# A change to a kernel

A Trainium2 kernel in Tile for eight cores. Each change is traced through the code before it is run; then its result is given, and at the end why.

## The inputs

From the reference program:

~~~python
D_MODEL = 2048
BATCH = 1
SEQ = 256
DEPTH = 1
ATT_HEAD_DIM = 64
ATT_Q_HEADS = 16
ATT_KV_HEADS = 4
ATT_GROUP = ATT_Q_HEADS // ATT_KV_HEADS
WINDOW = 128
ATT_BLOCK = WINDOW
ATT_WIDTH = ATT_Q_HEADS * ATT_HEAD_DIM
KV_WIDTH = ATT_KV_HEADS * ATT_HEAD_DIM
POOL_WINDOWS = (2, 4, 8, 16)
POOL_GROUPS = len(POOL_WINDOWS)
POOL_WIDTH = D_MODEL // 2
POOL_GROUP_DIM = POOL_WIDTH // POOL_GROUPS
D_INNER = D_MODEL
SSM_HEAD_DIM = 64
SSM_HEADS = D_INNER // SSM_HEAD_DIM
SSM_GROUPS = 4
HEADS_PER_GROUP = SSM_HEADS // SSM_GROUPS
D_STATE = 128
CONV_K = 4
CHUNK = 128
CONV_CH = D_INNER + 2 * SSM_GROUPS * D_STATE
N_BRANCH = 3
D_FF = -(-8 * D_MODEL // (3 * 256)) * 256
EPS = 1e-6
IN_WIDTHS = (ATT_WIDTH, KV_WIDTH, KV_WIDTH, POOL_WIDTH, D_INNER, CONV_CH, SSM_HEADS, N_BRANCH * D_MODEL)
IN_COLS = sum(IN_WIDTHS)
kernel_name = 'hybrid_gated_swa_pool_ssd_block'
_drawn_inputs = setup_float32
def setup_float32(seed: int = 0) -> dict:
    key = jax.random.key(0)
    ks = jax.random.split(key, 24)
    f32 = jnp.float32
    def nrm(k, shape, scale):
        return jax.random.normal(k, shape, f32) * scale
    dt0 = jnp.exp(jax.random.uniform(ks[6], (DEPTH, SSM_HEADS), f32, np.log(1e-3), np.log(1e-1)))
    dt_bias = dt0 + jnp.log(-jnp.expm1(-dt0))
    a_log = jnp.log(jax.random.uniform(ks[7], (DEPTH, SSM_HEADS), f32, 1.0, 16.0))
    return {
        'x': nrm(ks[0], (BATCH, SEQ, D_MODEL), 1.0),
        'ln1_w': 1.0 + nrm(ks[1], (DEPTH, D_MODEL), 0.05),
        'w_in': nrm(ks[2], (DEPTH, D_MODEL, IN_COLS), D_MODEL ** -0.5),
        'attn_sink': nrm(ks[3], (DEPTH, ATT_Q_HEADS), 0.5),
        'conv_w': nrm(ks[4], (DEPTH, CONV_K, CONV_CH), CONV_K ** -0.5),
        'conv_b': nrm(ks[5], (DEPTH, CONV_CH), 0.02),
        'dt_bias': dt_bias,
        'a_log': a_log,
        'd_skip': 1.0 + nrm(ks[8], (DEPTH, SSM_HEADS), 0.1),
        'ssm_norm_w': 1.0 + nrm(ks[9], (DEPTH, D_INNER), 0.05),
        'pool_w': nrm(ks[10], (DEPTH, POOL_GROUPS, POOL_GROUP_DIM, POOL_GROUP_DIM), POOL_GROUP_DIM ** -0.5),
        'pool_scale': 1.0 + nrm(ks[11], (DEPTH, POOL_WIDTH), 0.1),
        'w_attn_br': nrm(ks[12], (DEPTH, ATT_WIDTH, D_MODEL), ATT_WIDTH ** -0.5),
        'w_pool_br': nrm(ks[13], (DEPTH, POOL_WIDTH, D_MODEL), POOL_WIDTH ** -0.5),
        'w_ssm_br': nrm(ks[14], (DEPTH, D_INNER, D_MODEL), D_INNER ** -0.5),
        'w_out': nrm(ks[15], (DEPTH, D_MODEL, D_MODEL), D_MODEL ** -0.5),
        'ln2_w': 1.0 + nrm(ks[16], (DEPTH, D_MODEL), 0.05),
        'w_gate_up': nrm(ks[17], (DEPTH, D_MODEL, 2 * D_FF), D_MODEL ** -0.5),
        'w_down': nrm(ks[18], (DEPTH, D_FF, D_MODEL), D_FF ** -0.5),
        'final_w': 1.0 + nrm(ks[19], (D_MODEL,), 0.05),
    }
def setup_float32(seed=0):
    import zlib
    import numpy as np
    out = dict(_drawn_inputs(seed))
    spreads = {}
    factors = {'attn_sink': 8.0, 'conv_b': 4.188}
    for name, (base, spread) in spreads.items():
        noise = np.random.default_rng([zlib.crc32(name.encode()), seed]).standard_normal(out[name].shape)
        drawn = base * np.exp(spread * noise) if base else spread * noise
        out[name] = __import__('jax').numpy.asarray(drawn.astype(out[name].dtype))
    for name, factor in factors.items():
        out[name] = (out[name] * factor).astype(out[name].dtype)
    return out
def setup_inputs():
    return {k: jnp.asarray(v).astype(jnp.bfloat16) for k, v in setup_float32(0).items()}
~~~

## The kernel

This version passes the check below. Parts that the changes do not touch are left out, as marked.

~~~python
import numpy as np
import ml_dtypes
from concourse import mybir
import concourse.bass as bass
from concourse.replica_groups import PhysicalAddress, get_dma_mask_from_physical, logical_to_physical_core_id
ALL = ("core_a", "core_b", "hbm")
P = 128
BF = mybir.dt.bfloat16
F32 = mybir.dt.float32
ACTF = mybir.ActivationFunctionType
OP = mybir.AluOpType
EPS = 1e-6
NEG = -1e30
def input_shard_spec():
    return {
        "w_attn_br": (None, None, ALL),
        "w_pool_br": (None, None, ALL),
        "w_ssm_br": (None, None, ALL),
        "w_out": (None, None, ALL),
        "w_down": (None, None, ALL),
        "ln2_w": (None, ALL),
        "ssm_norm_w": (None, ALL),
# ... lines 23 to 44 left out
def kernel(tc, ins, outs):
    nc = tc.nc
    T = nc.tensor
    V = nc.vector
    A = nc.scalar
    G = nc.gpsimd
    S = nc.sync
# ... lines 52 to 55 left out
    pid = nc.sync.partition_id()
# ... lines 57 to 65 left out
    ):
        def ps(shape=(P, 512), dt=F32, tag="ps"):
            return pp.tile(list(shape), dt, name=tag, tag=tag, bufs=5 if tag == "ps" else 3)
        def wtile(name, cols, tag=None, k=16):
            return wp.tile([P, k, cols], BF, name=name, tag=tag or name)
        cst = cp.tile([P, 8 * P], BF, name="cst")
# ... lines 72 to 75 left out
        amask = cst[:, 512:896]
        ones = cst[:, 896:1024]
        A.dma_start(out=cst[:, 0:256], in_=ctab[:, :])
        vr1 = cp.tile([16, P], BF, name="vr1")
        G.dma_start(out=vr1[:], in_=ins["ln1_w"][0].rearrange("(k p) -> k p", p=P))
        sqd = cp.tile([P, 2], F32, name="sqd")
        V.memset(sqd[:, 0:1], 1.0)
        V.memset(ones, 1.0)
        epsc = cp.tile([P, 1], F32, name="epsc")
        V.memset(epsc[:], EPS)
        eps4 = cp.tile([P, 1], F32, name="eps4")
        V.memset(eps4[:], 4 * EPS)
        A.preload_act_table_set("natural_log_exp_and_others")
        zw = cp.tile([P, 256], BF, name="zw", tag="fw")
        V.memset(zw[:], 0.0)
        pairv = pidv // 2
        zs = cp.tile([P, 2], BF, name="zs")
        V.tensor_copy(zs[:], zw[:, ds(pairv * 2, 2)])
        pwm = ps((P, 256), tag="pj")
        def warm(n):
            for i in range(n):
                T.matmul(pwm[:], ones, zw[:], start=True, stop=True)
        warm(11)
        x_sb = kp.tile([P, 2, 2048], BF, name="x_sb", tag="big", bufs=1)
        xr_ = ins["x"][0].rearrange("(b p) d -> p b d", p=P)
        win = ins["w_in"][0].rearrange("(k p) c -> p k c", p=P)
        pair = pid // 2
        par = pid % 2
        def load(dst, src, pieces):
            k = src.shape[1]
            n = {4: 5, 2: 3 if k == 8 else 2}.get(pieces, pieces)
            cuts = [i * k // n for i in range(n + 1)]
            for a, b in zip(cuts, cuts[1:]):
                S.dma_start(out=dst[:, a:b, :], in_=src[:, a:b, :])
        def load_x(c):
            S.dma_start(out=x_sb[:, :, c * 512:(c + 1) * 512], in_=xr_[:, :, c * 512:(c + 1) * 512])
        w_xs = wtile("w_xs", 256, "s0")
        def load_xs(c):
            S.dma_start(out=w_xs[:, 4 * c:4 * c + 4, :], in_=win[:, 4 * c:4 * c + 4, ds(pid * 256 + 4608, 256)])
        load_x(0)
        load_x(1)
        load_xs(0)
        load_x(2)
        load_xs(1)
        load_x(3)
        load_xs(2)
        load_xs(3)
        zg = wtile("zg", 1024, "L")
        w_z = zg[:, :, 0:256]
        w_bc = wtile("w_bc", 128)
        w_dt = wtile("w_dt", 32, k=2)
        S.dma_start(out=w_dt[:], in_=ins["w_in"][0][ds(pid * 256, 256), 7680:7712].rearrange("(k p) c -> p k c", p=P))
        load(w_bc, win[:, :, ds(par * 512 + pair * 128 + 6656, 128)], 4)
        load(w_z, win[:, :, ds(pid * 256 + 2560, 256)], 4)
        w_f2 = wtile("w_f2", 320, "f2")
        load(w_f2[:, :, 0:64], win[:, :, ds(pair * 64 - par * 256 + 1280, 64)], 2)
        load(w_f2[:, :, 64:320], win[:, :, ds(pair * 256 - par * 1536 + 1536, 256)], 4)
        w_g = [zg[:, :, 256 * (i + 1):256 * (i + 2)] for i in range(3)]
        def load_g(br):
            load(w_g[br], win[:, :, ds(pid * 256 + (7712 + br * 2048), 256)], 4)
        load_g(0)
        load_g(1)
        hj = cp.tile([P, 8], BF, name="hj")
        wgu_ = ins["w_gate_up"][0].rearrange("(k p) c -> p k c", p=P)
        nhalf = cp.tile([P, 8], F32, name="nhalf")
        G.memset(nhalf[:], -0.5)
        vra = cp.tile([15, P], BF, name="vra")
        vrb = cp.tile([5, P], BF, name="vrb")
# ... lines 144 to 149 left out
        G.dma_start(out=vra[12:14, :], in_=cb_[0, ds(pidg * 256, 256)].rearrange("(j p) -> j p", p=P))
        G.dma_start(out=vra[8:12, :], in_=cw[:, ds(bcg_off, 128)])
        G.dma_start(out=vra[14:15, :], in_=cb_[:, ds(bcg_off, 128)])
        smalls = cp.tile([P, 14], BF, name="smalls")
        G.dma_start(out=smalls[:, 0:4], in_=ins["dt_bias"][0].partition_broadcast(P))
        G.dma_start(out=smalls[:, 4:8], in_=ins["a_log"][0].partition_broadcast(P))
        G.dma_start(out=smalls[:, 8:12], in_=ins["d_skip"][0].partition_broadcast(P))
        G.dma_start(out=smalls[:, 12:14], in_=ins["attn_sink"][0].partition_broadcast(P))
        G.dma_start(out=vrb[0:2, :], in_=ins["ssm_norm_w"][0].rearrange("(j p) -> j p", p=P))
        G.dma_start(out=vrb[2:4, :], in_=ins["ln2_w"][0].rearrange("(j p) -> j p", p=P))
        G.dma_start(out=vrb[4:5, :], in_=ins["pool_scale"][:, ds(pidg * 128, 128)])
        band = cp.tile([P, 384], BF, name="band")
        G.dma_start(out=band[:], in_=btab[ds(pidg, 1), :, :].rearrange("o p c -> (o p) c"))
        xr = kp.tile([P, 3, 260], BF, name="xr")
        G.memset(xr[:, :, 0:3], 0.0)
        def gbuf(name, shape, dt=BF):
            return cp.tile(shape, dt, name=name, tag=name)
        hT = cp.tile([P, 16, 256], BF, name="hT", tag="hT")
        BC = gbuf("BC", [P, 2, 256])
        ap_g = gbuf("ap_g", [P, 2, 8, 256])
        attg = ap_g[:, 0]
        pqx = gbuf("pqx", [P, 2, 512])
        dtg = gbuf("dtg", [P, 8, 8], F32)
        kvx = gbuf("kvx", [P, 2, 128])
        ymg = ap_g[:, 1]
        ssmg = gbuf("ssmg", [P, 8, 512])
        mrgg = gbuf("mrgg", [P, 2, 8, 2, 128])
        h2g = gbuf("h2g", [P, 2, 8, 2, 128])
        ssqg = gbuf("ssqg", [P, 8, 2], F32)
        sq2g = gbuf("sq2g", [P, 8, 2], F32)
        sq3g = gbuf("sq3g", [P, 2, 8], F32)
        shared = [BC[:], attg, pqx[:], kvx[:], dtg[:], ymg, ssmg[:], ssqg[:], *[g[:, th].rearrange("p r j t -> p r (j t)") for g in (mrgg, h2g) for th in range(2)], sq2g[:]]
        AGP = "R p f -> S p R f"
        with tc.collective(replica_groups=[list(range(8))], shared_outs=shared, sems=len(shared)) as cc:
            free_sems = list(cc.sems)
            def gather(dst, src):
                s = free_sems.pop(0)
                inc = cc.remote_dma_broadcast_einops(dst, src, remote_sem=s, repeat=AGP)
                cc.wait_inc(s, inc, acquire=[dst])
            def pair_exchange(dst, src):
                s = free_sems.pop(0)
                n = 0
                for arm in tc.SwitchCoreId([mybir.EngineType.Pool], n=128):
                    rank = arm.logical % 8
                    me = int(arm) % 128
                    n = 0
                    for r in (rank ^ 1, rank):
                        to = logical_to_physical_core_id(arm.logical - rank + r, arm.node_id_4)
                        pa = PhysicalAddress.from_phys(to, node_id=arm.node_id_4)
                        mask = get_dma_mask_from_physical(me, to)
                        n += mask.bit_count()
                        cc.remote_dma(dst[:, rank % 2], src, remote_sem=s, pid=pa.pnc, routing_id=pa.rid, dma_engine_mask=mask)
                cc.wait_inc(s, n, acquire=[dst])
            ss1 = kp.tile([P, 2, 4], F32, name="ss1")
            ln1c = cp.tile([P, 16], F32, name="ln1c")
            pxs = ps((P, 2, 256), tag="pj")
            def pair_mm(p, wt, k0, k1):
                for k in range(k0, k1):
                    for j in range(2):
                        T.matmul(p[:, j, :], wt[:, k, j * 128:(j + 1) * 128], hT[:, k, :], start=(k == 0 and j == 0), stop=(k == 15 and j == 1))
            def stats(c):
                cs = slice(c * 512, (c + 1) * 512)
                junka = kp.tile([P, 512], BF, name="junka", tag="j1")
                A.activation(junka[:], x_sb[:, 0, cs], ACTF.Square, accum_out=ss1[:, 0, c:c + 1])
                junkv = kp.tile([P, 512], BF, name="junkv", tag="j2")
                V.scalar_tensor_tensor(junkv[:], x_sb[:, 1, cs], 1.0, x_sb[:, 1, cs], OP.mult, OP.mult,
                                       accum_out=ss1[:, 1, c:c + 1])
            pts = {}
            def transp(c):
                pts[c] = [ps((P, 2, 256), BF) for _ in range(2)]
                for kk in range(4):
                    for b in range(2):
                        k = c * 4 + kk
                        T.transpose(pts[c][kk // 2][:, kk % 2, b * 128:(b + 1) * 128], x_sb[:, b, k * 128:(k + 1) * 128], ident)
            def evac(c):
                V.tensor_tensor(hT[:, c * 4:c * 4 + 2, :], pts[c][0][:], ln1c[:, c * 4:c * 4 + 2].unsqueeze(2).to_broadcast([P, 2, 256]), OP.mult)
                for kk in range(2, 4):
                    k = c * 4 + kk
                    A.activation(hT[:, k, :], pts[c][1][:, kk - 2, :], ACTF.Copy, scale=ln1c[:, k:k + 1])
            pv = ps((P, 64), BF, tag="pj")
            T.transpose(pv[:, 0:16], vr1[:], ident[0:16, 0:16])
# ... lines 231 to 243 left out
            hTo = kp.tile([P, 2, 256], BF, name="hTo")
# ... lines 245 to 252 left out
            dts = kp.tile([P, 8, 2, 4], F32, name="dts")
            A.copy(dts[:].rearrange("p r b h -> p b r h"), pdt[:].rearrange("p b (r h) -> p b r h", h=4))
            s_dt = free_sems.pop(0)
            inc = cc.remote_dma_broadcast_einops(dtg[:], dts[:].rearrange("p r b h -> p r (b h)"), remote_sem=s_dt, rearrange="R P S F -> S P R F")
            cc.wait_inc(s_dt, inc, acquire=[dtg[:]])
            pair_mm(pxs, w_xs, 12, 16)
            def diag_rows(name, r, n):
                hi = kp.tile([P, n, 128], BF, name=name + "h", tag="dgh")
                lo = kp.tile([P, n, 128], BF, name=name + "l", tag="dgl")
                for b in range(n):
                    V.tensor_scalar(hi[:, b, :], ident, r[:, b:b + 1], None, OP.mult)
                    V.scalar_tensor_tensor(lo[:, b, :], ident, r[:, b:b + 1], hi[:, b, :], OP.mult, OP.subtract)
                return hi, lo
            def bcast_rows(hi, lo):
                p = ps((P, 256))
                T.matmul(p[:], ones, hi[:], start=True, stop=False)
                T.matmul(p[:], ones, lo[:], start=False, stop=True)
                return p
            ms = kp.tile([P, 2], F32, name="ms")
            V.tensor_reduce(ms[:], ss1[:], mybir.AxisListType.X, OP.add)
            sd = kp.tile([P, 2], F32, name="sd")
            A.activation(sd[:], ms[:], ACTF.Ln, bias=epsc[:], scale=1.0 / 2048)
            rstd1 = kp.tile([P, 2], F32, name="rstd1")
# ... lines 276 to 279 left out
            pbc = ps((P, 256), tag="pj")
            def bc_mm(k0, k1):
                for k in range(k0, k1):
                    T.matmul(pbc[:], w_bc[:, k, :], hT[:, k, :], start=(k == 0), stop=(k == 15))
            bc_mm(0, 12)
            prb = bcast_rows(dh, dl)
            r1B = kp.tile([P, 256], F32, name="r1B")
            A.copy(r1B[:], prb[:])
            aexp = cp.tile([P, 4], F32, name="aexp")
# ... lines 289 to 291 left out
            pz = ps((P, 2, 256), tag="pj")
            pair_mm(pz, w_z, 0, 16)
            pwd = cp.tile([P, 1], F32, name="pwd")
# ... lines 295 to 300 left out
            vca = cp.tile([P, 16], F32, name="vca")
            V.tensor_copy(vca[:, 0:15], pva[:, 0:15])
            hv = cp.tile([P, 16], F32, name="hv")
            V.tensor_scalar(hv[:, 0:15], vca[:, 0:15], 0.5, None, OP.mult)
            def r1x(n):
                return r1B[:].unsqueeze(1).to_broadcast([P, n, 256])
            V.tensor_tensor(xr[:, 0:2, 3:259], pxs[:], r1x(2), OP.mult)
            V.tensor_tensor(xr[:, 2, 3:259], pbc[:], r1B[:], OP.mult)
            xcT = kp.tile([P, 3, 256], BF, name="xcT")
            accs, ths = {}, {}
            def conv_acc(i):
                acc = accs[i] = kp.tile([P, 256], F32, name="acc", tag=f"acc{i}")
                V.tensor_scalar(acc[:], xr[:, i, 0:256], hv[:, 4 * i:4 * i + 1], hv[:, 12 + i:13 + i], OP.mult, OP.add)
                for kk in range(1, 4):
                    V.scalar_tensor_tensor(acc[:], xr[:, i, kk:kk + 256], hv[:, 4 * i + kk:4 * i + kk + 1], acc[:], OP.mult, OP.add)
                th = ths[i] = kp.tile([P, 256], BF, name="thc", bufs=3)
                A.activation(th[:], acc[:], ACTF.Tanh)
            def conv_fin(i):
                V.scalar_tensor_tensor(xcT[:, i, :], ths[i][:], 1.0, accs[i][:], OP.add, OP.mult)
            pvb = ps((P, 64), BF)
            T.transpose(pvb[:, 0:5], vrb[:], ident[0:5, 0:5])
            kvm = kp.tile([P, 2, 64], BF, name="kvm")
            u_sb = kp.tile([P, 2, 256], BF, name="u_sb")
            pf = [ps((P, 320), tag="pj") for _ in range(2)]
# ... lines 325 to 332 left out
            dsum = kp.tile([P, 8], F32, name="dsum")
            V.tensor_reduce(dsum[:], dtg[:].rearrange("p r f -> p f r"), mybir.AxisListType.X, OP.add)
            dtr = kp.tile([P, 2, 4], F32, name="dtr")
            for b in range(2):
                V.scalar_tensor_tensor(dtr[:, b, :], dsum[:, 4 * b:4 * b + 4], rstd1[:, b:b + 1], smalls[:, 0:4], OP.mult, OP.add)
            ab = kp.tile([P, 8], F32, name="ab")
# ... lines 339 to 341 left out
            ex = kp.tile([P, 8], F32, name="ex")
            A.activation(ex[:], ab[:], ACTF.Exp, scale=-1.0)
            lg = kp.tile([P, 8], F32, name="lg")
# ... lines 345 to 348 left out
            zp = kp.tile([P, 2, 256], F32, name="zp")
            V.tensor_tensor(zp[:], pz[:], r1x(2), OP.mult)
            thz = kp.tile([P, 2, 256], BF, name="thz")
            A.activation(thz[:], zp[:], ACTF.Tanh, scale=0.5)
            dt_ = kp.tile([P, 2, 4], F32, name="dt_")
            V.scalar_tensor_tensor(dt_[:].rearrange("p b h -> p (b h)"), dtf, 0.0, lg[:], OP.max, OP.add)
            dta = kp.tile([P, 2, 4], BF, name="dta")
            for b in range(2):
                V.scalar_tensor_tensor(dta[:, b, :], dt_[:, b, :], -1.0, aexp[:], OP.mult, OP.mult)
            R = []
            for b, E in ((0, V), (1, G)):
                r = kp.tile([P, 4, 128], BF, name=f"R{b}", tag=f"R{b}")
# ... lines 361 to 370 left out
            zz = kp.tile([P, 2, 256], F32, name="zz", tag="f2z")
            V.scalar_tensor_tensor(zz[:], thz[:], 1.0, zp[:], OP.add, OP.mult)
            vcb = cp.tile([P, 12], F32, name="vcb")
            V.tensor_copy(vcb[:, 0:5], pvb[:, 0:5])
            dcol = cp.tile([P, 2], F32, name="dcol")
            V.tensor_copy(dcol[0:64, :], smalls[0:64, 8:12:2])
            V.tensor_copy(dcol[64:128, :], smalls[64:128, 9:12:2])
            nsk = cp.tile([P, 2, 2], F32, name="nsk")
            V.tensor_scalar(nsk[:], smalls[:, 12:14].unsqueeze(2).to_broadcast([P, 2, 2]), -1.0, None, OP.mult)
            gate = cp.tile([P, 3, 2, 256], BF, name="gate")
            pgt = {}
            def gate_mm(br, k0, k1):
                if k0 == 0:
                    pgt[br] = ps((P, 2, 256), tag="pj")
                pair_mm(pgt[br], w_g[br], k0, k1)
            def gate_fin(br):
                gp = kp.tile([P, 2, 256], F32, name="gp2", tag="zp")
                V.tensor_tensor(gp[:], pgt[br][:], r1x(2), OP.mult)
                A.activation(gate[:, br], gp[:], ACTF.Tanh, scale=0.5)
# ... lines 390 to 399 left out
            pqs = kp.tile([P, 512], BF, name="pqs")
            A.copy(pqs[:], pm[:])
            pair_exchange(pqx[:], pqs[:])
            pw = cp.tile([P, 2, 128], BF, name="pw")
# ... lines 404 to 407 left out
            qT = kp.tile([P, 256], BF, name="qT")
# ... lines 409 to 414 left out
            cbs = kp.tile([P, 2, 128], BF, name="cbs")
            V.tensor_tensor(cbs[:], pcb[:], tri.unsqueeze(1).to_broadcast([P, 2, 128]), OP.mult)
            b_nat = kp.tile([P, 128], BF, name="b_nat")
            A.copy(b_nat[:], pb[:])
            xdt = kp.tile([P, 2, 4, 64], BF, name="xdt")
# ... lines 420 to 424 left out
            dte = kp.tile([P, 4], F32, name="dte")
            A.activation(dte[:], pde[:], ACTF.Exp)
            D = []
            for b in range(2):
                pse = ps((P, 4, 128))
                T.matmul(pse[:], lst, R[b][:], start=True, stop=True)
                dec = kp.tile([P, 4, 128], BF, name=f"dec{b}")
# ... lines 432 to 435 left out
            eac = kp.tile([P, 4, 128], BF, name="eac")
            A.activation(eac[:], pac[:], ACTF.Exp)
            xw = kp.tile([P, 4, 64], BF, name="xw")
            V.tensor_tensor(xw[:], xdt[:, 0], dte[:].unsqueeze(2).to_broadcast([P, 4, 64]), OP.mult)
            M = []
            for b in range(2):
                m = kp.tile([P, 4, 128], BF, name=f"M{b}", tag=f"R{b}")
                V.tensor_tensor(m[:], D[b][:], cbs[:, b, :].unsqueeze(1).to_broadcast([P, 4, 128]), OP.mult)
                M.append(m)
            cts = kp.tile([P, 4, 128], BF, name="cts")
# ... lines 446 to 449 left out
            prev = kp.tile([P, 256], BF, name="prev")
# ... lines 451 to 465 left out
            kT = kp.tile([P, 256], BF, name="kT")
            A.copy(kT[:], pkt[:])
            ys = kp.tile([P, 2, 256], F32, name="ys", tag="f1y")
            gT = kp.tile([P, 2, 256], BF, name="gT")
            gn = kp.tile([P, 2, 256], BF, name="gn")
# ... lines 471 to 479 left out
            w_s0 = wtile("w_s0", 256, k=8)
            load(w_s0, wsv[:, 0:8, :], 2)
            V.tensor_tensor(gT[:], ys[:], zz[:], OP.mult)
            sqt = kp.tile([P, 2, 256], BF, name="sqt")
# ... lines 484 to 493 left out
            mx = kp.tile([P, 2, 2], F32, name="mx")
            sk = kp.tile([P, 2, 2], F32, name="sk")
            den = kp.tile([P, 2, 2], F32, name="den")
            nmx = kp.tile([P, 2, 2], F32, name="nmx")
            pr = kp.tile([P, 2, 384], BF, name="pr")
# ... lines 499 to 507 left out
            ym = kp.tile([P, 256], BF, name="ym")
# ... lines 509 to 515 left out
            ssq = kp.tile([P, 2], F32, name="ssq")
            V.tensor_copy(ssq[:], psq[:])
            gather(ssqg[:], ssq[:])
            w_s1 = wtile("w_s1", 256, k=8)
# ... lines 520 to 525 left out
            esk = kp.tile([P, 2, 2], F32, name="esk")
# ... lines 527 to 529 left out
            rin = kp.tile([P, 2, 2], F32, name="rin")
            V.reciprocal(rin[:], den[:])
            pr2 = kp.tile([P, 2, 384], BF, name="pr2")
            for h in range(2):
                V.tensor_scalar(pr2[:, h, 0:128], pr[:, h, 0:128], rin[:, h, 0:1], None, OP.mult)
                V.tensor_scalar(pr2[:, h, 128:384], pr[:, h, 128:384], rin[:, h, 1:2], None, OP.mult)
            gate_fin(1)
            gate_mm(2, 0, 6)
            ppt = ps((P, 6, 128), BF)
# ... lines 539 to 541 left out
            pT = kp.tile([P, 6, 128], BF, name="pT")
            V.tensor_copy(pT[:], ppt[:])
            gs = kp.tile([P, 4, 2], F32, name="gs")
            V.tensor_tensor(gs[:], ssqg[:, 0::2, :], ssqg[:, 1::2, :], OP.add)
            gs2 = kp.tile([P, 8], F32, name="gs2")
            V.tensor_scalar(gs2[:], gs[:].rearrange("p g b -> p (g b)"), 1.0 / 512, 4 * EPS, OP.mult, OP.add)
            grs = kp.tile([P, 8], F32, name="grs")
            G.tensor_tensor(grs[:], gs2[:], nhalf[:], OP.pow)
            rB = kp.tile([P, 4, 256], BF, name="rB")
            dgs = []
            for g2 in range(2):
                dg = kp.tile([P, 4, 128], BF, name="dg", bufs=2)
                V.tensor_tensor(dg[:], ident.unsqueeze(1).to_broadcast([P, 4, 128]), grs[:, 4 * g2:4 * g2 + 4].unsqueeze(2).to_broadcast([P, 4, 128]), OP.mult)
                dgs.append(dg)
            gate_mm(2, 6, 11)
            pat = ps((P, 256))
            for h in range(2):
                o = slice(h * 64, h * 64 + 64)
                T.matmul(pat[o, 0:128], kvx[:, 0, 0:64], pT[:, 3 * h, :], start=True, stop=True)
                T.matmul(pat[o, 128:256], kvx[:, 0, 0:64], pT[:, 3 * h + 1, :], start=True, stop=False)
                T.matmul(pat[o, 128:256], kvx[:, 0, 64:128], pT[:, 3 * h + 2, :], start=False, stop=True)
            gate_mm(2, 11, 16)
            attT = kp.tile([P, 256], BF, name="attT")
            A.copy(attT[:], pat[:])
            gather(attg, attT[:])
            w_o = wtile("w_o", 256, "s0")
            A.copy(w_o[:, 0, 0:1], attT[:, 0:1])
            load(w_o, ins["w_out"][0].rearrange("(k p) c -> p k c", p=P), 4)
            g01t = wtile("g01t", 256, "f2")
            g01, g01b = g01t[:, 0:8], g01t[:, 8:16]
            load(g01t, wgu_[:, :, ds(pid * 704, 256)], 4)
            xsl = cp.tile([P, 2, 256], BF, name="xsl")
            G.tensor_copy(xsl[:], x_sb[:, :, ds(pidg * 256, 256)])
            id2 = cp.tile([P, P], BF, name="id2")
            G.tensor_scalar(id2[:], ident, 2.0, None, OP.mult)
            for g2 in range(2):
                prb = ps((P, 4, 128))
                T.matmul(prb[:], ones, dgs[g2][:], start=True, stop=True)
                A.copy(rB[:, 2 * g2:2 * g2 + 2, :], prb[:].rearrange("p (g b) t -> p g (b t)", b=2))
            gate_fin(2)
            mA = kp.tile([P, 2, 256], F32, name="mA", tag="f1y")
            mB = kp.tile([P, 2, 256], F32, name="mB", tag="f2z")
            def branch(w, rhs, ts):
                n = ts.stop - ts.start
                p = ps((P, 2, n))
                for j in range(2):
                    for r in range(8):
                        T.matmul(p[:, j, :], w[:, r, j * 128:(j + 1) * 128], rhs[:, r, ts], start=(r == 0), stop=(r == 7))
                return p
            p = branch(w_pb, ymg, slice(0, 256))
            po = [ps((P, 2, 128), tag="pj") for _ in range(2)]
            ssn = kp.tile([P, 16, 256], BF, name="ssn", tag="big", bufs=1)
            ssv = ssmg[:].rearrange("p r (j t) -> p (r j) t", j=2)
            def ssn_mul(E, th, groups):
                for g in groups:
                    o = ssn[:, 4 * g:4 * g + 4, th * 128:th * 128 + 128]
                    E.tensor_tensor(o, ssv[:, 4 * g:4 * g + 4, th * 128:th * 128 + 128],
                                    rB[:, g, th * 128:th * 128 + 128].unsqueeze(1).to_broadcast([P, 4, 128]), OP.mult)
            ssn_mul(V, 0, range(4))
            ssn_mul(V, 1, range(4))
            V.scalar_tensor_tensor(mA[:], gate[:, 1], 1.0, p[:], OP.add, OP.mult)
            mT = kp.tile([P, 2, 2, 128], BF, name="mT")
            for th in range(2):
                ts = slice(th * 128, th * 128 + 128)
                p = branch(w_ab, attg, ts)
                V.scalar_tensor_tensor(mB[:, :, ts], gate[:, 0, :, ts], 1.0, p[:], OP.add, OP.mult)
                V.tensor_tensor(mA[:, :, ts], mA[:, :, ts], mB[:, :, ts], OP.add)
                p = ps((P, 2, 128))
                for r in range(16):
                    for j in range(2):
                        T.matmul(p[:, j, :], (w_s0 if r < 8 else w_s1)[:, r % 8, j * 128:(j + 1) * 128], ssn[:, r, ts], start=(r == 0 and j == 0), stop=(r == 15 and j == 1))
                V.scalar_tensor_tensor(mB[:, :, ts], gate[:, 2, :, ts], 1.0, p[:], OP.add, OP.mult)
                V.tensor_tensor(mT[:, th], mA[:, :, ts], mB[:, :, ts], OP.add)
                gather(mrgg[:, th].rearrange("p r j t -> p r (j t)"), mT[:, th].rearrange("p j t -> p (j t)"))
                if th == 0:
                    u01a = wtile("u01a", 256, "u01", 8)
                    V.tensor_copy(u01a[:, 0, 0:1], mT[:, 0, 0, 0:1])
                    load(u01a, wgu_[:, 0:8, ds(pid * 704 + 5632, 256)], 2)
            h2 = kp.tile([P, 2, 2, 128], BF, name="h2")
            x2 = kp.tile([P, 2, 2, 128], BF, name="x2")
            sq2 = kp.tile([P, 2, 2, 128], BF, name="sq2")
            ln2b = vcb[:, 2:4].unsqueeze(2).to_broadcast([P, 2, 128])
            for th in range(2):
                for j in range(2):
                    T.matmul(po[th][:, j, :], xsl[:, th, j * 128:(j + 1) * 128], id2[:], start=(j == 0), stop=False)
                for j in range(2):
                    for k in range(16):
                        T.matmul(po[th][:, j, :], w_o[:, k, j * 128:(j + 1) * 128], mrgg[:, th, k // 2, k % 2, :], start=False, stop=(j == 1 and k == 15))
                V.tensor_tensor(h2[:, th], po[th][:], ln2b, OP.mult)
                gather(h2g[:, th].rearrange("p r j t -> p r (j t)"), h2[:, th].rearrange("p j t -> p (j t)"))
                if th == 0:
                    u01b = wtile("u01b", 256, "u01b", 8)
                    V.tensor_copy(u01b[:, 0, 0:1], h2[:, 0, 0, 0:1])
                    load(u01b, wgu_[:, 8:16, ds(pid * 704 + 5632, 256)], 2)
                if th == 1:
                    gru = wtile("gru", 1024, "L")
                    V.tensor_copy(gru[:, 0, 0:1], h2[:, 1, 0, 0:1])
                    load(gru[:, :, 0:448], wgu_[:, :, ds(pid * 704 + 256, 448)], 8)
                    load(gru[:, :, 512:960], wgu_[:, :, ds(pid * 704 + 5632 + 256, 448)], 8)
                A.activation(sq2[:, th], po[th][:], ACTF.Square)
                A.activation(x2[:, th], po[th][:], ACTF.Copy, scale=0.5)
            psq2 = ps((P, 2))
            for b in range(2):
                for j in range(2):
                    T.matmul(psq2[:, b:b + 1], sq2[:, b, j, :], ones[:, 0:1], start=(j == 0), stop=(j == 1))
            ssq2 = kp.tile([P, 2], F32, name="ssq2")
            V.tensor_copy(ssq2[:], psq2[:])
            gather(sq2g[:], ssq2[:])
            gr = gru[:, :, 0:512]
            ur = gru[:, :, 512:1024]
            wd = ins["w_down"][0].rearrange("(r q) c -> q r c", r=8)
            dn01 = wtile("dn01", 256, "s0")
            dn = [dn01[:, 0:8], dn01[:, 8:16], None, None, None]
            load(dn[0], wd[0:128, :, :], 2)
            load(dn[1], wd[128:256, :, :], 2)
            def load_dn(f, tag, gate_ap):
                V.tensor_tensor(hj[:, 2 + f:3 + f], gate_ap, dn_old[tag][:, 0, 0:1], OP.mult)
                dn[f] = wtile(f"dn{f}", 256, tag, k=8)
                load(dn[f], wd[f * 128:(f + 1) * 128, :, :], 2)
            dn_old = {"w_s0": w_s0, "w_s1": w_s1, "w_pb": w_pb}
            x3t = kp.tile([P, 2, 8, 256], BF, name="x3t", tag="big", bufs=1)
            G.memset(x3t[:], 0.0)
            G.memset(sq3g[:], 0.0)
            def gproj(wt, c0):
                p = ps((P, 256), tag="pj")
                for k in range(16):
                    w = wt[k // 8][:, k % 8, c0:c0 + 128] if isinstance(wt, tuple) else wt[:, k, c0:c0 + 128]
                    T.matmul(p[:].rearrange("p (h t) -> p h t", h=2), w, h2g[:, :, k // 2, k % 2, :], start=(k == 0), stop=(k == 15))
                return p
            pgs = [ps((P, 256)) for _ in range(4)]
            for th in range(2):
                for f in range(4):
                    for k in range(16):
                        w = ((g01, g01b), (u01a, u01b))[f // 2][k // 8]
                        T.matmul(pgs[f][:, th * 128:th * 128 + 128], w[:, k % 8, (f % 2) * 128:(f % 2) * 128 + 128],
                                 h2g[:, th, k // 2, k % 2, :], start=(k == 0), stop=(k == 15))
            r2a = kp.tile([P, 2], F32, name="r2a")
            V.tensor_reduce(r2a[:], sq2g[:].rearrange("p r b -> p b r"), mybir.AxisListType.X, OP.add)
            V.tensor_scalar(r2a[:], r2a[:], 1.0 / 2048, 4 * EPS, OP.mult, OP.add)
            r2 = kp.tile([P, 2], F32, name="r2")
            G.tensor_tensor(r2[:], r2a[:], nhalf[:, 0:2], OP.pow)
            dh, dl = diag_rows("d2", r2, 2)
            prb = bcast_rows(dh, dl)
            r2B = kp.tile([P, 256], F32, name="r2B")
            A.copy(r2B[:], prb[:])
            r2H = kp.tile([P, 256], F32, name="r2H")
            A.activation(r2H[:], prb[:], ACTF.Copy, scale=0.5)
            actg = []
            for i, t in enumerate(("ap_g", "hT", "ssmg")):
                at = cp.tile([P, 2, 8, 256], BF, name=f"act{i}", tag=t)
                actg += [at[:, 0], at[:, 1]]
            x3g = [x3t[:, b] for b in range(2)]
            shared2 = [*actg[:5], actg[5][0:64], *x3g, sq3g[:]]
        with tc.collective(replica_groups=[list(range(8))], shared_outs=shared2, sems=len(shared2) + 1, stream="ffn") as cc:
            free_sems = list(cc.sems)
            def gate_act(pg, n):
                gs_ = kp.tile([P, 256], BF, name="gs_", bufs=3)
                V.tensor_tensor(gs_[0:n, :], pg, r2B[0:n, :], OP.mult)
                th = kp.tile([P, 256], BF, name="thf", bufs=2)
                A.activation(th[0:n, :], gs_[0:n, :], ACTF.Tanh, scale=0.5)
                a1 = kp.tile([P, 256], BF, name="a1", bufs=4)
                V.scalar_tensor_tensor(a1[0:n, :], th[0:n, :], 1.0, gs_[0:n, :], OP.add, OP.mult)
                return a1
            def up_act(a1, pu, n, ft):
                us = kp.tile([P, 256], BF, name="us", bufs=3)
                V.tensor_tensor(us[0:n, :], pu, r2H[0:n, :], OP.mult)
                ac = kp.tile([P, 256], BF, name="ac", bufs=4)
                V.tensor_tensor(ac[0:n, :], a1[0:n, :], us[0:n, :], OP.mult)
                gather(actg[ft][0:n], ac[0:n, :])
                return ac
            a1s = [gate_act(pgs[f][:], 128) for f in range(2)]
# ... lines 713 to 715 left out
            for f in range(3):
                pg = gproj(gr, f * 128)
                a1s.append(gate_act(pg[:], 128))
            G.tensor_copy(gru[:, :, 448:512], gru[:, :, 896:960])
            ac = up_act(a1s[0], gproj(ur, 0)[:], 128, 2)
            load_dn(2, "w_s0", ac[:, 0:1])
            load_dn(3, "w_s1", ac[:, 1:2])
            p5 = gproj(gr, 384)
            a1 = gate_act(p5[0:64, :], 64)
            up_act(a1, p5[64:128, :], 64, 5)
            for f in range(1, 3):
                pu = gproj(ur, f * 128)
                ac = up_act(a1s[f], pu[:], 128, 2 + f)
                if f == 1:
# ... lines 730 to 733 left out
                    load_dn(4, "w_pb", ac[:, 0:1])
            S.dma_start(out=actg[5][64:128, 0::2, :], in_=actg[5][0:64, 1::2, :])
            fw = cp.tile([P, 256], BF, name="fw", tag="fw")
            S.dma_start(out=fw[:], in_=ins["final_w"][:].partition_broadcast(P))
            A.activation(sqd[:, 1:2], sqd[:, 0:1], ACTF.Sqrt)
            pd = [ps((P, 256)) for _ in range(2)]
            for b in range(2):
                for j in range(2):
                    T.matmul(pd[b][:, j * 128:(j + 1) * 128], x2[:, b, j, :], ident, start=(j == 0), stop=False)
            outv = out[0].rearrange("(b p) d -> b p d", p=P)
            ot2 = cp.tile([P, 2, 2048], BF, name="ot2", tag="mrgg")
            def send_rank0(b, y3, s3):
                sy, sq = free_sems.pop(0), free_sems.pop(0)
                for arm in tc.SwitchCoreId([mybir.EngineType.Pool], n=128):
                    rank = arm.logical % 8
                    me = int(arm) % 128
                    phys = [logical_to_physical_core_id(arm.logical - rank + r, arm.node_id_4) for r in range(8)]
                    pa = PhysicalAddress.from_phys(phys[0], node_id=arm.node_id_4)
                    mask = get_dma_mask_from_physical(me, phys[0])
                    to = dict(pid=pa.pnc, routing_id=pa.rid, dma_engine_mask=mask)
                    cc.remote_dma(x3g[b][:, rank, :], y3, remote_sem=sy, **to)
                    cc.remote_dma(sq3g[:, b, rank:rank + 1], s3, remote_sem=sq, **to)
                    if rank == 0:
                        total = sum(get_dma_mask_from_physical(p, me).bit_count() for p in phys)
                        cc.wait_inc(sy, total, acquire=[x3g[b]])
                        cc.wait_inc(sq, total, acquire=[sq3g[:, b, :]])
            def finish(b):
                t3 = kp.tile([P, 1], F32, name="t3", bufs=2)
                V.tensor_reduce(t3[:], sq3g[:, b, :], mybir.AxisListType.X, OP.add)
                s3 = kp.tile([P, 1], F32, name="s3f", bufs=2)
                A.activation(s3[:], t3[:], ACTF.Sqrt, bias=epsc[:], scale=1.0 / 2048)
                r3 = kp.tile([P, 1], F32, name="r3", bufs=2)
                V.reciprocal(r3[:], s3[:])
                xf = x3g[b].rearrange("p r c -> p (r c)")
                for c0, c1 in ((0, 768), (768, 1536)):
                    V.tensor_scalar(ot2[:, b, c0:c1], xf[:, c0:c1], r3[:], None, OP.mult)
                    S.dma_start(out=outv[b][:, c0:c1], in_=ot2[:, b, c0:c1])
                A.activation(ot2[:, b, 1536:2048], xf[:, 1536:2048], ACTF.Copy, scale=r3[:])
                A.dma_start(out=outv[b][:, 1536:2048], in_=ot2[:, b, 1536:2048])
            def down(b, f, last=False):
                bs = slice(b * 128, (b + 1) * 128)
                if f == 5:
                    for q in range(4):
                        T.matmul(pd[b][:], actg[5][:, 2 * q, bs], dn5[:, q, :], start=False, stop=False)
                else:
                    for r in range(8):
                        T.matmul(pd[b][:], actg[f][:, r, bs], dn[f][:, r, :], start=False, stop=(last and r == 7))
            for f in (0, 1, 2, 3):
                for b in range(2):
                    down(b, f)
            for b in range(2):
                down(b, 5)
                down(b, 4, True)
                y3 = kp.tile([P, 256], BF, name="y3", bufs=2)
                V.tensor_tensor(y3[:], pd[b][:], fw[:], OP.mult)
                s3 = kp.tile([P, 1], F32, name="s3", bufs=2)
                junk = kp.tile([P, 256], BF, name="junk3", bufs=2)
                A.activation(junk[:], pd[b][:], ACTF.Square, accum_out=s3[:])
                send_rank0(b, y3[:], s3[:])
            for b in range(2):
                finish(b)
~~~

## The check

Each version is built for the chip and then run in the instruction-level simulator with its race detector on. The run must end, and the outputs must be finite and agree with the reference within bounds. A version can fail by a data race, a semaphore race, a deadlock, NaN or inf, wrong values, a read of memory that it has not written, or a refusal by the build. The simulator fills memory that was never written with NaN and refuses most reads of bytes that still belong to an earlier tile. Tile gives a tile its slot at its first write; tiles of one tag take their slots in the order in which the code first writes them, while other ready work may be reordered; a deadlock over slots is found when the kernel is built.

## Change 1, to the kernel above

~~~diff
--- before.py
+++ after.py
@@ -112,14 +112,10 @@
         w_xs = wtile("w_xs", 256, "s0")
         def load_xs(c):
             S.dma_start(out=w_xs[:, 4 * c:4 * c + 4, :], in_=win[:, 4 * c:4 * c + 4, ds(pid * 256 + 4608, 256)])
-        load_x(0)
-        load_x(1)
-        load_xs(0)
-        load_x(2)
-        load_xs(1)
-        load_x(3)
-        load_xs(2)
-        load_xs(3)
+        for c in range(4):
+            load_x(c)
+        for c in range(4):
+            load_xs(c)
         zg = wtile("zg", 1024, "L")
         w_z = zg[:, :, 0:256]
         w_bc = wtile("w_bc", 128)
@@ -177,7 +173,6 @@
         h2g = gbuf("h2g", [P, 2, 8, 2, 128])
         ssqg = gbuf("ssqg", [P, 8, 2], F32)
         sq2g = gbuf("sq2g", [P, 8, 2], F32)
-        sq3g = gbuf("sq3g", [P, 2, 8], F32)
         shared = [BC[:], attg, pqx[:], kvx[:], dtg[:], ymg, ssmg[:], ssqg[:], *[g[:, th].rearrange("p r j t -> p r (j t)") for g in (mrgg, h2g) for th in range(2)], sq2g[:]]
         AGP = "R p f -> S p R f"
         with tc.collective(replica_groups=[list(range(8))], shared_outs=shared, sems=len(shared)) as cc:
@@ -574,11 +569,6 @@
             G.tensor_copy(xsl[:], x_sb[:, :, ds(pidg * 256, 256)])
             id2 = cp.tile([P, P], BF, name="id2")
             G.tensor_scalar(id2[:], ident, 2.0, None, OP.mult)
-            for g2 in range(2):
-                prb = ps((P, 4, 128))
-                T.matmul(prb[:], ones, dgs[g2][:], start=True, stop=True)
-                A.copy(rB[:, 2 * g2:2 * g2 + 2, :], prb[:].rearrange("p (g b) t -> p g (b t)", b=2))
-            gate_fin(2)
             mA = kp.tile([P, 2, 256], F32, name="mA", tag="f1y")
             mB = kp.tile([P, 2, 256], F32, name="mB", tag="f2z")
             def branch(w, rhs, ts):
@@ -589,7 +579,11 @@
                         T.matmul(p[:, j, :], w[:, r, j * 128:(j + 1) * 128], rhs[:, r, ts], start=(r == 0), stop=(r == 7))
                 return p
             p = branch(w_pb, ymg, slice(0, 256))
-            po = [ps((P, 2, 128), tag="pj") for _ in range(2)]
+            for g2 in range(2):
+                prb = ps((P, 4, 128))
+                T.matmul(prb[:], ones, dgs[g2][:], start=True, stop=True)
+                A.copy(rB[:, 2 * g2:2 * g2 + 2, :], prb[:].rearrange("p (g b) t -> p g (b t)", b=2))
+            gate_fin(2)
             ssn = kp.tile([P, 16, 256], BF, name="ssn", tag="big", bufs=1)
             ssv = ssmg[:].rearrange("p r (j t) -> p (r j) t", j=2)
             def ssn_mul(E, th, groups):
@@ -606,47 +600,41 @@
                 p = branch(w_ab, attg, ts)
                 V.scalar_tensor_tensor(mB[:, :, ts], gate[:, 0, :, ts], 1.0, p[:], OP.add, OP.mult)
                 V.tensor_tensor(mA[:, :, ts], mA[:, :, ts], mB[:, :, ts], OP.add)
-                p = ps((P, 2, 128))
-                for r in range(16):
-                    for j in range(2):
-                        T.matmul(p[:, j, :], (w_s0 if r < 8 else w_s1)[:, r % 8, j * 128:(j + 1) * 128], ssn[:, r, ts], start=(r == 0 and j == 0), stop=(r == 15 and j == 1))
-                V.scalar_tensor_tensor(mB[:, :, ts], gate[:, 2, :, ts], 1.0, p[:], OP.add, OP.mult)
-                V.tensor_tensor(mT[:, th], mA[:, :, ts], mB[:, :, ts], OP.add)
+                for j in range(2):
+                    p = ps((P, 128))
+                    for r in range(16):
+                        T.matmul(p[:], (w_s0 if r < 8 else w_s1)[:, r % 8, j * 128:(j + 1) * 128], ssn[:, r, ts], start=(r == 0), stop=(r == 15))
+                    V.scalar_tensor_tensor(mB[:, j, ts], gate[:, 2, j, ts], 1.0, p[:], OP.add, OP.mult)
+                    V.tensor_tensor(mT[:, th, j, :], mA[:, j, ts], mB[:, j, ts], OP.add)
                 gather(mrgg[:, th].rearrange("p r j t -> p r (j t)"), mT[:, th].rearrange("p j t -> p (j t)"))
                 if th == 0:
                     u01a = wtile("u01a", 256, "u01", 8)
-                    V.tensor_copy(u01a[:, 0, 0:1], mT[:, 0, 0, 0:1])
+                    V.tensor_copy(u01a[:, 0, 0:1], mT[:, 0, 1, 0:1])
                     load(u01a, wgu_[:, 0:8, ds(pid * 704 + 5632, 256)], 2)
             h2 = kp.tile([P, 2, 2, 128], BF, name="h2")
             x2 = kp.tile([P, 2, 2, 128], BF, name="x2")
             sq2 = kp.tile([P, 2, 2, 128], BF, name="sq2")
-            ln2b = vcb[:, 2:4].unsqueeze(2).to_broadcast([P, 2, 128])
             for th in range(2):
+                po = [ps((P, 128), tag="pj"), ps((P, 128), tag="ps" if th else "pj")]
                 for j in range(2):
-                    T.matmul(po[th][:, j, :], xsl[:, th, j * 128:(j + 1) * 128], id2[:], start=(j == 0), stop=False)
+                    T.matmul(po[j][:], xsl[:, th, j * 128:(j + 1) * 128], id2[:], start=True, stop=False)
                 for j in range(2):
                     for k in range(16):
-                        T.matmul(po[th][:, j, :], w_o[:, k, j * 128:(j + 1) * 128], mrgg[:, th, k // 2, k % 2, :], start=False, stop=(j == 1 and k == 15))
-                V.tensor_tensor(h2[:, th], po[th][:], ln2b, OP.mult)
+                        T.matmul(po[j][:], w_o[:, k, j * 128:(j + 1) * 128], mrgg[:, th, k // 2, k % 2, :], start=False, stop=(k == 15))
+                    V.tensor_scalar(h2[:, th, j, :], po[j][:], vcb[:, 2 + j:3 + j], None, OP.mult)
                 gather(h2g[:, th].rearrange("p r j t -> p r (j t)"), h2[:, th].rearrange("p j t -> p (j t)"))
                 if th == 0:
                     u01b = wtile("u01b", 256, "u01b", 8)
-                    V.tensor_copy(u01b[:, 0, 0:1], h2[:, 0, 0, 0:1])
+                    V.tensor_copy(u01b[:, 0, 0:1], h2[:, 0, 1, 0:1])
                     load(u01b, wgu_[:, 8:16, ds(pid * 704 + 5632, 256)], 2)
                 if th == 1:
                     gru = wtile("gru", 1024, "L")
-                    V.tensor_copy(gru[:, 0, 0:1], h2[:, 1, 0, 0:1])
+                    V.tensor_copy(gru[:, 0, 0:1], h2[:, 1, 1, 0:1])
                     load(gru[:, :, 0:448], wgu_[:, :, ds(pid * 704 + 256, 448)], 8)
                     load(gru[:, :, 512:960], wgu_[:, :, ds(pid * 704 + 5632 + 256, 448)], 8)
-                A.activation(sq2[:, th], po[th][:], ACTF.Square)
-                A.activation(x2[:, th], po[th][:], ACTF.Copy, scale=0.5)
-            psq2 = ps((P, 2))
-            for b in range(2):
                 for j in range(2):
-                    T.matmul(psq2[:, b:b + 1], sq2[:, b, j, :], ones[:, 0:1], start=(j == 0), stop=(j == 1))
-            ssq2 = kp.tile([P, 2], F32, name="ssq2")
-            V.tensor_copy(ssq2[:], psq2[:])
-            gather(sq2g[:], ssq2[:])
+                    A.activation(sq2[:, th, j, :], po[j][:], ACTF.Square)
+                    A.activation(x2[:, th, j, :], po[j][:], ACTF.Copy, scale=0.5)
             gr = gru[:, :, 0:512]
             ur = gru[:, :, 512:1024]
             wd = ins["w_down"][0].rearrange("(r q) c -> q r c", r=8)
@@ -659,18 +647,27 @@
                 dn[f] = wtile(f"dn{f}", 256, tag, k=8)
                 load(dn[f], wd[f * 128:(f + 1) * 128, :, :], 2)
             dn_old = {"w_s0": w_s0, "w_s1": w_s1, "w_pb": w_pb}
-            x3t = kp.tile([P, 2, 8, 256], BF, name="x3t", tag="big", bufs=1)
+            x3t = kp.tile([P, 2, 8, 258], BF, name="x3t", tag="big", bufs=1)
             G.memset(x3t[:], 0.0)
-            G.memset(sq3g[:], 0.0)
             def gproj(wt, c0):
                 p = ps((P, 256), tag="pj")
                 for k in range(16):
                     w = wt[k // 8][:, k % 8, c0:c0 + 128] if isinstance(wt, tuple) else wt[:, k, c0:c0 + 128]
                     T.matmul(p[:].rearrange("p (h t) -> p h t", h=2), w, h2g[:, :, k // 2, k % 2, :], start=(k == 0), stop=(k == 15))
                 return p
+            def sq2_sum():
+                psq2 = ps((P, 2))
+                for b in range(2):
+                    for j in range(2):
+                        T.matmul(psq2[:, b:b + 1], sq2[:, b, j, :], ones[:, 0:1], start=(j == 0), stop=(j == 1))
+                ssq2 = kp.tile([P, 2], F32, name="ssq2")
+                V.tensor_copy(ssq2[:], psq2[:])
+                gather(sq2g[:], ssq2[:])
             pgs = [ps((P, 256)) for _ in range(4)]
             for th in range(2):
                 for f in range(4):
+                    if th == 0 and f == 2:
+                        sq2_sum()
                     for k in range(16):
                         w = ((g01, g01b), (u01a, u01b))[f // 2][k // 8]
                         T.matmul(pgs[f][:, th * 128:th * 128 + 128], w[:, k % 8, (f % 2) * 128:(f % 2) * 128 + 128],
@@ -691,7 +688,7 @@
                 at = cp.tile([P, 2, 8, 256], BF, name=f"act{i}", tag=t)
                 actg += [at[:, 0], at[:, 1]]
             x3g = [x3t[:, b] for b in range(2)]
-            shared2 = [*actg[:5], actg[5][0:64], *x3g, sq3g[:]]
+            shared2 = [*actg[:5], actg[5][0:64], *x3g]
         with tc.collective(replica_groups=[list(range(8))], shared_outs=shared2, sems=len(shared2) + 1, stream="ffn") as cc:
             free_sems = list(cc.sems)
             def gate_act(pg, n):
@@ -742,33 +739,29 @@
                     T.matmul(pd[b][:, j * 128:(j + 1) * 128], x2[:, b, j, :], ident, start=(j == 0), stop=False)
             outv = out[0].rearrange("(b p) d -> b p d", p=P)
             ot2 = cp.tile([P, 2, 2048], BF, name="ot2", tag="mrgg")
-            def send_rank0(b, y3, s3):
-                sy, sq = free_sems.pop(0), free_sems.pop(0)
+            def send_rank0(b, y3):
+                sy = free_sems.pop(0)
                 for arm in tc.SwitchCoreId([mybir.EngineType.Pool], n=128):
                     rank = arm.logical % 8
                     me = int(arm) % 128
                     phys = [logical_to_physical_core_id(arm.logical - rank + r, arm.node_id_4) for r in range(8)]
                     pa = PhysicalAddress.from_phys(phys[0], node_id=arm.node_id_4)
                     mask = get_dma_mask_from_physical(me, phys[0])
-                    to = dict(pid=pa.pnc, routing_id=pa.rid, dma_engine_mask=mask)
-                    cc.remote_dma(x3g[b][:, rank, :], y3, remote_sem=sy, **to)
-                    cc.remote_dma(sq3g[:, b, rank:rank + 1], s3, remote_sem=sq, **to)
+                    cc.remote_dma(x3g[b][:, rank, :], y3, remote_sem=sy, pid=pa.pnc, routing_id=pa.rid, dma_engine_mask=mask)
                     if rank == 0:
                         total = sum(get_dma_mask_from_physical(p, me).bit_count() for p in phys)
                         cc.wait_inc(sy, total, acquire=[x3g[b]])
-                        cc.wait_inc(sq, total, acquire=[sq3g[:, b, :]])
             def finish(b):
                 t3 = kp.tile([P, 1], F32, name="t3", bufs=2)
-                V.tensor_reduce(t3[:], sq3g[:, b, :], mybir.AxisListType.X, OP.add)
+                V.tensor_reduce(t3[:], x3g[b][:, :, 256:258].bitcast(F32).rearrange("p r o -> p (r o)"), mybir.AxisListType.X, OP.add)
                 s3 = kp.tile([P, 1], F32, name="s3f", bufs=2)
                 A.activation(s3[:], t3[:], ACTF.Sqrt, bias=epsc[:], scale=1.0 / 2048)
                 r3 = kp.tile([P, 1], F32, name="r3", bufs=2)
                 V.reciprocal(r3[:], s3[:])
-                xf = x3g[b].rearrange("p r c -> p (r c)")
-                for c0, c1 in ((0, 768), (768, 1536)):
-                    V.tensor_scalar(ot2[:, b, c0:c1], xf[:, c0:c1], r3[:], None, OP.mult)
-                    S.dma_start(out=outv[b][:, c0:c1], in_=ot2[:, b, c0:c1])
-                A.activation(ot2[:, b, 1536:2048], xf[:, 1536:2048], ACTF.Copy, scale=r3[:])
+                for r0, r1 in ((0, 3), (3, 6)):
+                    V.tensor_scalar(ot2[:, b, r0 * 256:r1 * 256].rearrange("p (r c) -> p r c", c=256), x3g[b][:, r0:r1, 0:256], r3[:], None, OP.mult)
+                    S.dma_start(out=outv[b][:, r0 * 256:r1 * 256], in_=ot2[:, b, r0 * 256:r1 * 256])
+                A.activation(ot2[:, b, 1536:2048].rearrange("p (r c) -> p r c", c=256), x3g[b][:, 6:8, 0:256], ACTF.Copy, scale=r3[:])
                 A.dma_start(out=outv[b][:, 1536:2048], in_=ot2[:, b, 1536:2048])
             def down(b, f, last=False):
                 bs = slice(b * 128, (b + 1) * 128)
@@ -784,11 +777,10 @@
             for b in range(2):
                 down(b, 5)
                 down(b, 4, True)
-                y3 = kp.tile([P, 256], BF, name="y3", bufs=2)
-                V.tensor_tensor(y3[:], pd[b][:], fw[:], OP.mult)
-                s3 = kp.tile([P, 1], F32, name="s3", bufs=2)
+                y3 = kp.tile([P, 258], BF, name="y3", bufs=2)
                 junk = kp.tile([P, 256], BF, name="junk3", bufs=2)
-                A.activation(junk[:], pd[b][:], ACTF.Square, accum_out=s3[:])
-                send_rank0(b, y3[:], s3[:])
+                A.activation(junk[:], pd[b][:], ACTF.Square, accum_out=y3[:, 256:258].bitcast(F32))
+                V.tensor_tensor(y3[:, 0:256], pd[b][:], fw[:], OP.mult)
+                send_rank0(b, y3[:])
             for b in range(2):
                 finish(b)
~~~

### Trace

1. Hunks in order.
 a. `load_x`/`load_xs`: same eight DMAs into `x_sb` and `w_xs`, new issue order.
 b. `sq3g` removed (64 B, pool `cp`).
 c. The two `prb` tiles (tag ps) and `gate_fin(2)` move behind `branch(w_pb, ...)`. The early `po` (pj) goes.
 d. SSM branch: two `[P,128]` ps tiles per `th`, one per `j`.
 e. `po` becomes two tiles per `th`: pj, pj, then pj, ps. `h2`, `sq2` and `x2` are written per `j`.
 f. `psq2` and its gather move into `sq2_sum()`, called at `th == 0 and f == 2`.
 g. `x3t` rows grow from 256 to 258. The memset of `sq3g` goes.
 h. `shared2` loses an entry, so the semaphore count changes.
 i. `send_rank0`: one remote DMA and one semaphore per `b`.
 j. `finish` and `y3`: the sum travels as fp32 in columns 256:258.

2. Loads. Trips c=0..3 of `load_x(c)` write columns 0:512 ... 1536:2048. `load_xs(c)` writes k 0:4 ... 12:16. All eight regions are still covered once, on one issuing engine. Consumers wait per data dependency, so only time changes.

3. Does the ps tag (5 slots) lock up around hunk c? Before it come `ppt`, then `pat`. Then branch `p`, `prb` 0, `prb` 1: exactly five if nothing is released, and `ppt` is released by `V.tensor_copy(pT[:], ppt[:])`, `pat` by `A.copy(attT[:], pat[:])`. The branch tile `p` is held until `V.scalar_tensor_tensor(mA[:], gate[:, 1], 1.0, p[:], ...)`, which sits on VectorE behind `ssn_mul`, which needs `rB`, which needs both `prb`. These need only `dgs` and two slots. `dgs` was written earlier. The name `p` is not reassigned between the branch and the mA line, since the moved loop uses `prb`. No cycle. If PE runs `branch(w_pb)` first, it waits for the gather of `ymg`, whose source does not depend on `rB`. Closed.

4. pj tag (3 slots) in the same area. `pgt[2]` is released by `gate_fin(2)`, which is still before the first `po` write. For th=0: `po[0]`, `po[1]` in pj. For th=1: `po[0]` in pj, `po[1]` in ps. Each is released by its two activations and the `tensor_scalar`. The third pj tile needs `pgt[2]`'s or an older slot. The later `gproj` tiles follow th=1. None of the releasing instructions waits on a later pj tile, so this terminates.

5. SSM branch by hand. th=0, j=0: r=0 start, r=1..15 accumulate, stop at 15, own bank. Then `mB[:, 0, 0:128] = (gate[:, 2, 0, ts]+1)*p`, all `[P,128]`; `mT[:, 0, 0, :]` gets the sum. j=1 does likewise in another bank. `mB[:, j, ts]` overwrites values that `V.tensor_tensor(mA[:, :, ts], mA..., mB...)` read earlier on the same engine, an edge that is tracked. At th=1, j=1 the same holds for columns 128:256. The gather reads all of `mT[:, th]`, with both writes before it. The gating read is now `mT[:, 0, 1, 0:1]`, written in the j=1 trip.

6. `po`. Each tile has its own bank with `start=True` from the `xsl`/`id2` product, then 16 matmuls with `start=False`, stop at k=15. The Trainium skill's PSUM page says `first_mm` clears bits over the bank holding the output, and two live tiles do not share a bank here. So opening `po[1]` before finishing `po[0]` harms nothing. `vcb[:, 2 + j:3 + j]` is an fp32 `[P,1]` scalar and gives the columns that `ln2b` held: 2 and 3. Values agree.

7. Moved statistics. Order of first writes in ps: `po[1]` (th=1), `pgs[0]`, `pgs[1]`, `psq2`, `pgs[2]`, then `pgs[3]`. The sixth takes `po[1]`'s slot, freed by its activations, which depend on no `pgs`. Next is `prb` from `bcast_rows`, with four `pgs` held until `gate_act`. It takes `psq2`'s slot, freed by `V.tensor_copy(ssq2[:], psq2[:])`. The fifth slot suffices. In `psq2`, b=0 runs start then add in column 0; b=1 start clears bits but not the data of column 0. The `pgs` th=1 start likewise leaves the finished th=0 half intact. `sq2g` is read by `V.tensor_reduce(r2a[:], ...)` after the gather's wait with `acquire=[dst]`.

8. Pool queue: `G.memset(x3t[:], 0.0)` now precedes the `sq2g` gather. It waits for `ssn`'s readers (tag big, one slot), the SSM matmuls, which are long before `h2` and independent of `sq2g`. No loop across cores results.

9. Semaphores. First collective: 13 shared entries and 13 gathers or exchanges as before, with only the place of `sq2g` in issue order changed and identical on each core. Second: before, 9 entries + 1 = 10, used 6 gathers + 4. After: `[*actg[:5], actg[5][0:64], *x3g]` is 5+1+2 = 8, plus 1 = 9; used 6 + 2 = 8. `pop(0)` never runs dry, and no semaphore is shared by both `b`. Rank 0 waits for the total of eight senders' mask counts on `sy`, one DMA each. Removing the `sq` wait is matched by removing the transfer it guarded.

10. Space. `x3t` is 2·8·258·2 = 8256 B against 8192 for `x_sb` and `ssn`: +64. `y3` is 516 B, padded 544 against 512, two buffers: +64. `s3` goes, 2·32: −64. `sq3g` goes: −64. The net is zero.

11. The packed fp32. `y3[:, 256:258].bitcast(F32)` starts at byte 512 and is `[P,1]`; aligned. ScalarE writes it in SBUF as fp32, so the sum is not accumulated in bf16. VectorE writes bytes 0:512. The remote DMA reads all 516, after both writers. At the receiver, rank r's row begins at 516r, its sum at 516r+512: r=0 gives 512, r=3 gives 2060, r=7 gives 4124; b=1 adds 4128. All are multiples of 4. `[P,8,2]` bf16 becomes `[P,8,1]` fp32 with step 129, and merging with a unit dim is expressible. Reduced to `t3` `[P,1]`.

12. Are the bytes initialised on cores other than rank 0? `G.memset(x3t[:], 0.0)` covers all 258 columns. `t3` is then 0 and `sqrt(EPS)` is finite and nonzero.

13. Does the bf16-typed transfer harm the fp32 bits? Both sides are BF, so there is no cast and bytes are copied. The low half of an fp32 sum viewed as bf16 can, about once in 256, look like NaN or inf; with 2048 sums, some will. If the simulator tests DMA data by dtype, that would be a false NaN. The Trainium skill does not say, and nothing printed shows such a test. Arithmetic instructions never read these columns as bf16: `x3g[b][:, r0:r1, 0:256]` and `[:, 6:8, 0:256]` skip them. It remains as a risk.

14. `finish` output: r0:r1 = 0:3 fills columns 0:768, 3:6 fills 768:1536, 6:8 fills 1536:2048. Shapes `[P,3,256]` and `[P,2,256]` match on both sides. VectorE and ScalarE both read `pd[b]` in one bank; the tile framework serialises that pair.

15. Left-out lines (the `_consts` and shard spec, the loads of `w_pb`) decide nothing here. No fault was found. The riskiest new access is the fp32 sum sent inside a bf16 row, closed by the full memset, the 4-byte aligned offsets and `acquire=[x3g[b]]`; what stays open is a dtype-based NaN test on the DMA. The forecast is that this version passes.

Verdict before the run: it passes the check (chance of passing: 79 in 100).

### Result

The version produced NaN or inf.

~~~text
concourse.bass_interp.WorkerFailure: Worker process crashed during simulation: 2 (exit code 1), 4 (exit code 1), 5 (exit code 1)
Worker 2 raised bass_rust.NonfiniteError: y3_2364 has 1 nan elements, 0.0030281007751937986%
(The other workers' errors are in this exception's `raised`, and on stderr.)
~~~

## Trying a fix

Step 13 named this fault and left it open: `y3_2364` holds 128 x 258 = 33024 bf16 elements, and one NaN is the reported 0.003028%. A repair can send halves that are finite as bf16: a rounded sum plus its remainder, which keep the two columns and the single transfer.

~~~diff
--- before.py
+++ after.py
@@ -753,7 +753,9 @@
                         cc.wait_inc(sy, total, acquire=[x3g[b]])
             def finish(b):
-                t3 = kp.tile([P, 1], F32, name="t3", bufs=2)
-                V.tensor_reduce(t3[:], x3g[b][:, :, 256:258].bitcast(F32).rearrange("p r o -> p (r o)"), mybir.AxisListType.X, OP.add)
-                s3 = kp.tile([P, 1], F32, name="s3f", bufs=2)
+                t8 = kp.tile([P, 8], F32, name="t8", tag="s3f", bufs=2)
+                V.tensor_reduce(t8[:], x3g[b][:, :, 256:258], mybir.AxisListType.X, OP.add)
+                t3 = kp.tile([P, 1], F32, name="t3", tag="t3", bufs=2)
+                V.tensor_reduce(t3[:], t8[:], mybir.AxisListType.X, OP.add)
+                s3 = kp.tile([P, 1], F32, name="s3f", tag="s3f", bufs=2)
                 A.activation(s3[:], t3[:], ACTF.Sqrt, bias=epsc[:], scale=1.0 / 2048)
                 r3 = kp.tile([P, 1], F32, name="r3", bufs=2)
@@ -780,5 +782,8 @@
                 y3 = kp.tile([P, 258], BF, name="y3", bufs=2)
                 junk = kp.tile([P, 256], BF, name="junk3", bufs=2)
-                A.activation(junk[:], pd[b][:], ACTF.Square, accum_out=y3[:, 256:258].bitcast(F32))
+                s3 = kp.tile([P, 1], F32, name="s3", tag="t3", bufs=2)
+                A.activation(junk[:], pd[b][:], ACTF.Square, accum_out=s3[:])
+                V.tensor_copy(y3[:, 256:257], s3[:])
+                V.tensor_tensor(y3[:, 257:258], s3[:], y3[:, 256:257], OP.subtract)
                 V.tensor_tensor(y3[:, 0:256], pd[b][:], fw[:], OP.mult)
                 send_rank0(b, y3[:])
~~~

Both tail columns are now ordinary finite bf16 numbers, and their sum keeps about 16 bits of each core's total, ample for the norm. The memset still covers cores other than rank 0. The new tiles share the tags `t3` and `s3f` at 32 B, so space stays level, and every earlier holder has readers that wait on nothing later. A wrong value or race hidden by the early stop is the remaining risk. Chance of passing: 87 in 100.

The patched version passed the check.

The run confirms that sending a rounded sum and its remainder, both finite in bf16, clears the stop and that no second fault was behind it in the simulator; the patched version was not run on a chip. The patch cures the fault and keeps one transfer and one semaphore per `b`. It gives up the sum's exact fp32 bits and adds small VectorE instructions: two per `b` on each sender, and one more reduction in each `finish(b)`. It removes bit patterns to which only the check objects, not a fault that a chip would meet.

## Why change 1 failed

The percentage in the message shows that `y3` was tested for finiteness as bf16 over all 258 columns, and the equal dtypes on both sides of the transfer did not exempt it. The check likely fired where `send_rank0(b, y3[:])` hands the whole BF tile to `cc.remote_dma`; the message names the tile, not the instruction.

Before the change, `s3` and `sq3g` were F32 tiles with a transfer of their own, and `y3` held bf16 products alone.

On a chip the DMA has equal dtypes and copies bytes, and no instruction of the failing version computes on those columns as bf16: only the checker objects.

The trace in hindsight. Step 13 reached the mechanism and then discounted it: "nothing printed shows such a test". Its own figures, one pattern in about 256 and 2048 sums, give about eight bad patterns, so under a dtype-based test failure was near certain. The forecast of 79 therefore rested on there being no such test. The stated check makes NaN or inf a failure, and `y3 = kp.tile([P, 258], BF, ...)` with the unrestricted `send_rank0(b, y3[:])` made the bf16 view the one to examine. Step 11 called the packed sum sound on alignment and precision and did not ask what its low half is as bf16. Step 15 offered the memset, the offsets and `acquire=` as closure, none of which bears on bit patterns. The arithmetic of steps 9 and 10 holds, with two of the six gathers of the second collective likely in left-out lines.

To carry over. When a change packs fp32 bits into a bf16 tile that is then read or moved in that dtype, work out what each half looks like in the tile's declared dtype and how many values are sent. Sending the value rounded to bf16, with its remainder in the next column, keeps both elements finite for sums of ordinary size and loses only the last bits.
